# A change to a kernel

A Trainium2 kernel in raw Bass. Each change is traced through the code before it is run; then its result is given, and at the end why.

## The inputs

From the reference program:

~~~python
D_MODEL = 1024
BATCH = 1
SEQ = 512
DEPTH = 1
D_MIX = D_MODEL
D_S5 = D_MIX // 2
S5_GROUP = 16
N_S5_GROUPS = D_S5 // S5_GROUP
S5_STATE = 64
D_GDN = D_MIX - D_S5
GDN_HEAD_DIM = 128
N_GDN_HEADS = D_GDN // GDN_HEAD_DIM
CONV_WIDTH = 4
CHUNK = 64
D_IN = D_S5 + 4 * D_GDN + 2 * N_GDN_HEADS
N_EXPERT_GROUPS = 4
EXPERTS_PER_GROUP = 8
N_EXPERTS = N_EXPERT_GROUPS * EXPERTS_PER_GROUP
TOP_K_IN_GROUP = 2
D_EXPERT = D_MODEL // 4
N_MOD = 6
EPS = 1e-6
POOL_WIDTH = D_MODEL // 2
POOL_GROUPS = 4
POOL_GROUP_DIM = POOL_WIDTH // POOL_GROUPS
POOL_WINDOWS = (2, 4, 8, 16)
LRU_WIDTH = D_MODEL
LRU_HEADS = 16
LRU_HEAD_DIM = LRU_WIDTH // LRU_HEADS
RG_C = 8.0
IN_COLS = POOL_WIDTH + 2 * LRU_WIDTH + 2 * D_MODEL
N_GROUPS = 4
EXP_PER_GROUP = 4
N_EXP = N_GROUPS * EXP_PER_GROUP
TOP_K = 2
D_EXPERT_2 = D_MODEL // 2
_drawn_inputs = setup_inputs
def setup_inputs(seed=0):
    out = dict(first_inputs(seed))
    for name, value in second_inputs(seed + 1).items():
        if name != "x":
            out[name + "_2"] = value
    return out
def setup_inputs(seed=0):
    import zlib
    import numpy as np
    out = dict(_drawn_inputs(seed))
    spreads = {}
    factors = {'norm1_g': 4.548,
     'norm2_g': 3.514,
     'lam_re': 200.0,
     'lam_im': 3.611,
     'log_step': 3.437,
     's5_b_re': 6.56,
     's5_b_im': 21.31,
     's5_c_re': 4.607,
     's5_c_im': 21.588,
     'w_glu': 4.769,
     'b_glu': 55.818,
     'gdn_norm_g': 5.109,
     'norm1_g_2': 3.65,
     'pool_scale_2': 4.949,
     'conv_b_2': 2.999,
     'rg_b_r_2': 32.185,
     'rg_b_i_2': 8.0,
     'norm2_g_2': 2.743,
     'router_group_b_2': 5.149,
     'router_expert_b_2': 24.968,
     'norm_f_g_2': 22.9}
    for name, (base, spread) in spreads.items():
        noise = np.random.default_rng([zlib.crc32(name.encode()), seed]).standard_normal(out[name].shape)
        drawn = base * np.exp(spread * noise) if base else spread * noise
        out[name] = jnp.asarray(drawn.astype(out[name].dtype))
    for name, factor in factors.items():
        out[name] = (out[name] * factor).astype(out[name].dtype)
    return out
~~~

## The kernel

This version passes the check below. Parts that the changes do not touch are left out, as marked.

~~~python
from contextlib import ExitStack
import concourse.bass as bass
from concourse import mybir
F32 = mybir.dt.float32
I32 = mybir.dt.int32
U32 = mybir.dt.uint32
ALU = mybir.AluOpType
ACT = mybir.ActivationFunctionType
AX = mybir.AxisListType
P = 128
T = 512
NT = T // P
D = 1024
KD = D // P
HALF = 512
EPS = 1e-6
EXTRA = 13
LAST_SEM = 256
CH = 64
NH = 4
# ... lines 21 to 34 left out
GLU0 = 17
# ... lines 36 to 54 left out
        self.slots, self.early, self.router, self.bias, self.gu, self.dn, self.gate = slots, early, router, bias, gu, dn, gate
# ... lines 56 to 68 left out
        self.steps, self.last, self.ups, self.downs = [], [], [], []
# ... lines 70 to 74 left out
        self.last = [0] * len(self.units)
# ... lines 76 to 105 left out
        self.eng, self.sem, self.n = eng, sem, 0
# ... lines 107 to 110 left out
    def link(self, ins):
        self.eng.wait_ge(self.sem, self.mark(ins))
def at(ap, name):
    o = 0
    for n, k in COLS:
        if n == name:
            return ap[:, o:o + k]
        o += k
# ... lines 119 to 130 left out
def over(ap, k):
    return ap.unsqueeze(2).to_broadcast([ap.shape[0], ap.shape[1], k])
def rows_of(ap, k):
    return ap.unsqueeze(1).to_broadcast([ap.shape[0], k, ap.shape[1]])
class Stream:
# ... lines 136 to 150 left out
    def wait(self, pe, n):
        pe.wait_ge(self.m.w_ready[n % RING], self.loads(n))
    def free(self, ins, n):
        ins.then_inc(self.m.w_free[n % RING], 1)
    def wait_used(self, eng, n):
        eng.wait_ge(self.m.w_free[n % RING], self.frees(n))
def modulation_and_norm(nc, m, d, s5):
    with ExitStack() as ctx:
        sem = lambda name: ctx.enter_context(nc.semaphore(name))
# ... lines 160 to 166 left out
        junk = m.big[:, 7168:8192]
        b_rep = m.big[:, 10240:12288].rearrange("p (i r c) -> p i r c", i=NS5, r=2)
        a = m.big[:, 12288:14336].rearrange("p (r n) -> p r n", r=2)
        shift, scale = m.big[:, 6096:6104], m.big[:, 6104:6112]
        c_act = ctx.enter_context(nc.sbuf_tensor("c_act", [P, KD], F32))
        sc = ctx.enter_context(nc.sbuf_tensor("s5_sc", [P, 20, NS5], F32))
# ... lines 173 to 177 left out
        ps = ctx.enter_context(nc.psum_tensor("ada_ps", [P, 4, HALF], F32))
        tp = ctx.enter_context(nc.psum_tensor("s5_tp", [P, 2, HALF], F32))
        ap = ctx.enter_context(nc.psum_tensor("n1_ps", [P, 2, HALF], F32))
        par, const, c_done, cb_done = sem("a_par"), sem("a_const"), sem("a_cact"), sem("a_cbc")
# ... lines 182 to 186 left out
            (sem(f"n1_{n}") for n in ("sq", "inv", "root", "scaled", "cols", "scale", "tr", "out", "done"))
# ... lines 188 to 191 left out
        with nc.Block() as block:
# ... lines 193 to 200 left out
            def _(pool):
# ... lines 202 to 235 left out
                for r in range(4):
                    rows = slice(32 * r, 32 * r + 32)
                    for j in range(4):
                        to = s5.perm[rows, j, :].rearrange("p (g j h) -> p g j h", g=2, j=4)[:, :, j, :]
# ... lines 240 to 297 left out
            def _(dve):
                st = Steps(dve, own)
                tt, ts, stt = dve.tensor_tensor, dve.tensor_scalar, dve.scalar_tensor_tensor
# ... lines 301 to 508 left out
def token_mixer(nc, m, d, s5, g):
    with ExitStack() as ctx:
        sem = lambda name: ctx.enter_context(nc.semaphore(f"s5_{name}"))
        buf = m.spare.rearrange("p (n t) -> p n t", n=4)
        by_time = lambda ap: ap.rearrange("p (j n) -> p n j", j=4)
        ps = ctx.enter_context(nc.psum_tensor("s5_ps", [P, 8, HALF], F32))
        to_row, back, states, y_ps = ps[:, 4:8, :], ps[:, 4, :], ps[:, 5:7, :], ps[:, 7, :]
        mm, copied, term, conv, sil = (sem(n) for n in ("mm", "copied", "term", "conv", "sil"))
# ... lines 517 to 519 left out
        gel_mm, sig, yout = sem("gmm"), sem("sig"), sem("yout")
        angle, waves, act_own = sem("angle"), sem("waves"), sem("aown")
        partial = buf[:, 0, :]
        h4 = lambda ap: ap.rearrange("p (h n) -> p h n", h=NH)
        by_tile = lambda ap, n: ap.rearrange("p (t h n) -> p t h n", t=NT, h=NH)
        free, state = s5.c_pow[:].rearrange("p i r c -> p (i r c)"), s5.x[:]
        qk, cm, vn = by_tile(free[:, 0:1024], CH), free[:, 1024:2048].rearrange("p (b n) -> p b n", b=4), \
            free[:, 1024:2048].rearrange("p (b n) -> p b n", b=2)
        decay = free[:, 1024:1536].rearrange("p (b n) -> p b n", b=2)
        w_t = by_tile(s5.x[:].rearrange("p r n -> p (r n)"), CH)
        cos_at, sin_at = m.big[:, 10240:12288], m.big[:, 12288:14336]
        sq, length = cos_at.rearrange("p (b n) -> p b n", b=4), cos_at[:, 0:HALF]
        k_tail = cos_at.rearrange("p (t n) -> p t n", t=NT)
# ... lines 533 to 541 stand in the diff
        (AD, NAB, SP, G, BETA, GC, EGC, BG, DT, EKT, EA) = (g.col[:, n, :] for n in range(11))
        gates = m.gates[:].rearrange("p (t n) -> p t n", t=NT)
# ... lines 544 to 546 left out
        sqd, ssum, rec, root, lens, normed = (sem(n) for n in ("sqd", "ssum", "rec", "root", "lens", "normed"))
        grows, scores, diff, dec, egr, qd, x1, xi_ps, xi_ev = \
# ... lines 549 to 556 stand in the diff
            else:
                eng.wait_ge(mm, n // 4 * 3 + n % 4 + 1)
        with nc.Block() as block:
            @block.sync
            def _(sp):
                m.stream.load(sp, IN0 + RING, OUT0 + 2)
            @block.vector
            def _(dve):
                st = Steps(dve, own)
                tt, ts, stt = dve.tensor_tensor, dve.tensor_scalar, dve.scalar_tensor_tensor
# ... lines 567 to 569 left out
                def scan(q):
# ... lines 571 to 591 left out
                    tt(pairs(s5.x[:, 0, :])[:, :, 1:], late(b), late(e), ALU.subtract).then_inc(x_out, 1)
                    dve.wait_ge(x_out, 2 * q + 1)
                    st.link(tt(pairs(b), pairs(a), sn, ALU.mult))
                    st.link(tt(pairs(e), pairs(c), cs, ALU.mult))
# ... lines 596 to 602 stand in the diff
                    st.link(stt(o[:, 2:], z[:, :T - 2], w(1), o[:, 2:], ALU.mult, ALU.add))
                    stt(o[:, 3:], z[:, :T - 3], w(0), o[:, 3:], ALU.mult, ALU.add).then_inc(conv, 1)
                st.link(tt(s5.cos, rows_of(m.t_row[:, 0:P], NS5), over(s5.turn4[:], P), ALU.mult))
                st.link(dve.tensor_scalar(s5.sin, s5.cos, ROUND, -ROUND, ALU.add, ALU.add))
                tt(s5.cos, s5.cos, s5.sin, ALU.subtract).then_inc(angle, 1)
# ... lines 608 to 610 left out
                tt(v3(AD), gates[:, :, 0:4], rows_of(row_at(m.rows, "dt_bias"), NT), ALU.add).then_inc(gv, 1)
# ... lines 612 to 614 left out
                tt(eye_c, m.ident[:, 0:CH], m.ident[:, CH:P], ALU.add).then_inc(lvc, 1)
                dve.wait_ge(ga, 2)
                st.link(stt(SP, AD, 0.0, SP, ALU.max, ALU.add))
                st.link(tt(v3(G), v3(SP), rows_of(EA[:, 0:NH], NT), ALU.mult))
# ... lines 619 to 621 left out
                tt(DT, ps[:, 3, 16:32], GC, ALU.subtract).then_inc(gcd, 1)
                for r in range(2):
# ... lines 624 to 631 stand in the diff
                    if t >= 2:
                        dve.wait_ge(x1, t - 1)
                    for s in half:
                        st.link(tt(h4(decay[s, t % 2, :]), rows[s, :, s], over(GC[s, 4 * t:4 * t + 4], CH), ALU.subtract))
                    ts(decay[:, t % 2, :], decay[:, t % 2, :], 0.0, None, ALU.min).then_inc(diff, 1)
                def lower(t):
                    b, d4 = (5, 6) if t % 2 == 0 else (2, 3), h4(decay[:, t % 2, :])
                    dve.wait_ge(dec, t + 1)
                    dve.wait_ge(scores, t + 1)
                    st.link(tt(d4, d4, rows_of(upto_c, NH), ALU.mult))
                    st.link(tt(lt[:, t], h4(ps[:, b[0], 256:512]), d4, ALU.mult))
                    st.link(tt(qk[:, t], h4(ps[:, b[1], 0:256]), d4, ALU.mult))
                    st.link(tt(lt[:, t], lt[:, t], h4(ps[:, b[0], 0:256]), ALU.mult))
# ... lines 645 to 651 stand in the diff
                    if i >= 4:
                        dve.wait_ge(cx, i - 3)
                    tt(h4(cm[:, i % 4, :]), lt[:, t], rows_of(lvl(lv), NH), ALU.mult).then_inc(cmr, 1)
                def update(i):
# ... lines 656 to 658 left out
                    if lv < 5:
                        both = xx[:, t].rearrange("p x h n -> p (x h n)")
                        tt(both, both, b, ALU.subtract).then_inc(done, 1)
                    else:
                        tt(xx[:, t, 1], xx[:, t, 1], h4(b[:, 256:512]), ALU.subtract).then_inc(done, 1)
                        dve.wait_ge(done, i + 1)
# ... lines 665 to 686 stand in the diff
                        .then_inc(yout, 1)
                scan(0)
# ... lines 689 to 718 left out
                        mask(i + 3)
                    update(i)
# ... lines 721 to 753 stand in the diff
                    product_of(act, q)
                    act.activation(m.u_t[:, q, :].rearrange("p (j n) -> p j n", j=4),
                                   ps[:, q, :].rearrange("p (n j) -> p j n", j=4), ACT.Copy).then_inc(copied, 1)
                def rows_out(q):
                    act.wait_ge(to_rows, 4)
                    act.activation(m.u_t[:, q, :].rearrange("p (i n) -> p i n", i=4), to_row[:, :, q * P:(q + 1) * P], ACT.Copy)\
# ... lines 760 to 770 stand in the diff
                def back_out(q):
                    act.wait_ge(to_ch, q + 1)
                    act.activation(m.u_t[:, q, :], back, ACT.Copy).then_inc(ch, 1)
# ... lines 774 to 780 stand in the diff
                def decays(t):
                    act.wait_ge(diff, t + 1)
                    act.activation(decay[:, t % 2, :], decay[:, t % 2, :], ACT.Exp).then_inc(dec, 1)
# ... lines 784 to 786 left out
                def tokens_out(t):
                    act.wait_ge(vk, t + 1)
                    act.activation(v_tok[:, t, :], ps[:, 3, :], ACT.Copy).then_inc(vk_ev, 1)
                    act.activation(k_tok[:, t, :], ps[:, 7, :], ACT.Copy).then_inc(vk_ev, 1)
                    for h in range(NH):
                        n, c = slice(h * P, (h + 1) * P), 4 * t + h
# ... lines 793 to 801 stand in the diff
                act.wait_ge(gm, 1)
                act.activation(partial, ps[:, 3, :], ACT.Copy).then_inc(gp, 1)
                act.wait_ge(angle, 1)
                own.link(act.activation(s5.sin, s5.cos, ACT.Sin, scale=TWO_PI))
                channels_out(0)
                own.link(act.activation(s5.cos, s5.cos, ACT.Abs))
                act.activation(s5.cos, s5.cos, ACT.Sin, scale=-TWO_PI, bias=s5.half_pi[:]).then_inc(waves, 1)
                act.wait_ge(gev, 1)
                act.activation(v3(BETA), gates[:, :, 4:8], ACT.Sigmoid).then_inc(ga, 1)
# ... lines 811 to 814 left out
                act.activation(EA[:, 0:NH], row_at(m.rows, "a_log"), ACT.Exp).then_inc(ga, 1)
# ... lines 816 to 822 left out
                for q in range(4):
# ... lines 824 to 853 stand in the diff
                    length_of(n)
# ... lines 855 to 857 left out
                silu(8)
                silu(9)
                act.wait_ge(rec, 1)
                act.activation(length, length, ACT.Sqrt).then_inc(root, 1)
# ... lines 862 to 872 left out
                for t in range(NT):
                    act.wait_ge(xi_ps, t + 1)
                    act.activation(xx[:, t, 0], h4(ps[:, (4, 7, 5, 6)[t], 0:256]), ACT.Copy).then_inc(xi_ev, 1)
                act.wait_ge(copied, 8)
                for i, (lv, t) in enumerate(steps):
# ... lines 878 to 880 left out
                    act.activation(w_t[:, t], h4(ps[:, i % 3, 0:256]), ACT.Copy).then_inc(w_ev, 1)
                    if i in (4, 8, 12, 16):
                        tokens_out(i // 4 - 1)
# ... lines 884 to 913 stand in the diff
                    if 4 <= n < 16:
# ... lines 915 to 919 left out
                def product(n):
                    c, j = IN0 + n // 4, n % 4
                    w = m.ring[:, c % RING, :].rearrange("p (k n) -> p k n", k=KD)
                    if j == 0:
                        m.stream.wait(pe, c)
# ... lines 925 to 1000 left out
                def score(t):
                    ba, bb, bc = (4, 5, 6) if t % 2 == 0 else (7, 2, 3)
                    pe.wait_ge(normed, 8)
# ... lines 1004 to 1007 left out
                    for h in range(NH):
                        n, c = slice(h * P, (h + 1) * P), 4 * t + h
                        last = pe.matmul(ps[:, ba, n], G[:, c:c + 1].to_broadcast([P, P]), m.upto[:], start=True, stop=True)
                    last.then_inc(grows, 1)
                    for h in range(NH):
                        c = 4 * t + h
                        for s in half:
                            pe.matmul(ps[s, bb, h * CH:h * CH + CH], BETA[s, c:c + 1].to_broadcast([CH, CH]), m.ident[s, s],
# ... lines 1016 to 1025 stand in the diff
                    pe.wait_ge(egr, 4)
                    for h in range(NH):
                        for s in half:
                            last = pe.matmul(ps[s, (4, 7, 5, 6)[t], h * CH:h * CH + CH], xx[s, t, 1, h, :], m.ident[s, s],
                                             start=True, stop=True)
                    last.then_inc(xi_ps, 1)
                def first(i):
                    lv, t = steps[i]
                    pe.wait_ge(cmr, i + 1)
                    if i >= 3:
                        pe.wait_ge(w_ev, i - 2)
# ... lines 1037 to 1046 left out
                def second(i):
                    lv, t = steps[i]
                    pe.wait_ge(w_ev, i + 1)
                    if i >= 3:
                        pe.wait_ge(done, i - 2)
# ... lines 1052 to 1059 left out
                def turn_tokens(t):
                    if t:
                        pe.wait_ge(vk_ev, 6 * t)
                    pe.wait_ge(sil, 12)
# ... lines 1064 to 1079 stand in the diff
                            pe.matmul(ps[s, b, n], xx[s, t, 0, h, :], v_tok[s, t, n], start=True, stop=True)
                    for h in range(NH):
                        n = slice(h * P, (h + 1) * P)
# ... lines 1083 to 1139 stand in the diff
                last.then_inc(gm, 1)
                product(0)
# ... lines 1142 to 1194 left out
                for i in range(3):
                    first(i)
                for i in range(20):
                    second(i)
                    if i + 3 < 20:
# ... lines 1200 to 1216 stand in the diff
        sp.wait_ge(c.up, c.ups[c.last[n - NU]])
    src = c.gu[job] if isinstance(job, int) else c.gu[bass.ds(job, 1)].rearrange("o p n -> (o p) n")
# ... lines 1219 to 1230 left out
def mix_and_route(nc, m, c, chunk0, gate, scale, shift, g_src):
    NE, NG, EG, F, NR, NP = c.NE, c.NG, c.EG, c.F, c.NR, c.NP
    NL, NS = NG + NE, NP + EXTRA
    with ExitStack() as ctx:
        sem = lambda name: ctx.enter_context(nc.semaphore(f"{c.tag}r_{name}"))
        sb = lambda name, shape, dt=F32: ctx.enter_context(nc.sbuf_tensor(f"{c.tag}r_{name}", shape, dt))
        ps = ctx.enter_context(nc.psum_tensor(f"{c.tag}r_ps", [P, 8, HALF], F32))
        mm, sc, ev, kept, sq, inv, root = (sem(n) for n in ("mm", "sc", "ev", "kept", "sq", "inv", "root"))
# ... lines 1239 to 1247 left out
        if g_src is not None:
            scale = m.mods[:, 2 * D:3 * D]
# ... lines 1250 to 1253 left out
        slots, both, oh = sb("slots", [P, NT, NE]), sb("both", [P, NT, NE]), sb("oh", [P, NT, 2, NE])
# ... lines 1255 to 1265 left out
        col = sb("col", [NE, 8])
# ... lines 1267 to 1280 left out
        with nc.Block() as block:
# ... lines 1282 to 1401 left out
            def _(dve):
                st = Steps(dve, own)
                tt, ts, stt, red = dve.tensor_tensor, dve.tensor_scalar, dve.scalar_tensor_tensor, dve.tensor_reduce
# ... lines 1405 to 1416 left out
                def normed(t):
# ... lines 1418 to 1523 left out
def experts(nc, m, c):
    HV, NP, NJ, NX = c.HV, c.NP, len(c.steps), len(c.units)
    with ExitStack() as ctx:
        sem = lambda name: ctx.enter_context(nc.semaphore(f"{c.tag}x_{name}"))
        sb = lambda name, shape, dt=F32: ctx.enter_context(nc.sbuf_tensor(f"{c.tag}x_{name}", shape, dt))
        free = m.y_t[:].rearrange("p k n -> p (k n)").rearrange("p (b n) -> p b n", b=4)
        xg, ysb, xt = free[:, 0:2, :], free[:, 2:4, :], sb("xt", [P, KD, P])
        hs, h, ht = sb("hs", [P, 256]), sb("h", [P, 256]), sb("ht", [P, 2, P])
        ps = ctx.enter_context(nc.psum_tensor(f"{c.tag}x_ps", [P, 8, HALF], F32))
# ... lines 1533 to 1639 left out
                def silu(j):
                    up_done(act, j)
                    if j:
                        act.wait_ge(hr, j)
                    act.activation(hs[:], ps[:, 2 + j % 2, 0:256], ACT.Silu).then_inc(sl, 1)
# ... lines 1645 to 1711 left out
def overflow(nc, m, c):
    with ExitStack() as ctx:
        sem = lambda name: ctx.enter_context(nc.semaphore(f"{c.tag}o_{name}"))
        sb = lambda name, shape, dt=F32: ctx.enter_context(nc.sbuf_tensor(f"{c.tag}o_{name}", shape, dt))
# ... lines 1716 to 1720 left out
        idx, to, dest = sb("idx", [P, 1], U32), sb("to", [P, 1], U32), sb("dest", [P, 2], U32)
        ps = ctx.enter_context(nc.psum_tensor(f"{c.tag}o_ps", [P, 8, HALF], F32))
# ... lines 1723 to 1726 left out
        def tiles(eng, body, before=None):
# ... lines 1728 to 1827 left out
def combine_and_norm(nc, m, d, c, g_src, next_g, next0, final_out):
    with ExitStack() as ctx:
        sem = lambda name: ctx.enter_context(nc.semaphore(f"{c.tag}c_{name}"))
# ... lines 1831 to 1833 left out
        ps = ctx.enter_context(nc.psum_tensor(f"{c.tag}c_ps", [P, 4, HALF], F32))
        g_in, g_in2, done, own, sq, inv, root, fin = (sem(n) for n in ("g", "g2", "done", "own", "sq", "inv", "root", "fin"))
# ... lines 1836 to 1906 left out
                def root_of(t):
                    act.wait_ge(inv, t + 1)
                    act.activation(ms[:, 0, t:t + 1], ms[:, 0, t:t + 1], ACT.Sqrt).then_inc(root, 1)
# ... lines 1910 to 1961 left out
    s.lru, s.gate, s.pool, s.pool_y = tiles(0, 8), tiles(4096, 8), tiles(8192, 4), tiles(10240, 4)
# ... lines 1963 to 1969 left out
        sem = lambda name: ctx.enter_context(nc.semaphore(f"p2_{name}"))
        sb = lambda name, shape: ctx.enter_context(nc.sbuf_tensor(f"p2_{name}", shape, F32))
        pz = ctx.enter_context(nc.psum_tensor("p2_pz", [P, 4, HALF], F32))
        ps = ctx.enter_context(nc.psum_tensor("p2_ps", [P, 4, HALF], F32))
# ... lines 1974 to 1981 left out
        own, pown, zeroed, dense_r, conv, gmm, ra, aa, sq, mu_r, mu_q, pin, pmm, pev, ca, cv, cnt_r, xdone = \
# ... lines 1983 to 2156 left out
        sem = lambda name: ctx.enter_context(nc.semaphore(f"mg_{name}"))
        ps = ctx.enter_context(nc.psum_tensor("mg_ps", [P, 4, HALF], F32))
        sg = ctx.enter_context(nc.sbuf_tensor("mg_sg", [P, 2, 2, T], F32))
        mm, used, own, done, g_in = sem("mm"), sem("used"), sem("own"), sem("done"), [sem("g0"), sem("g1")]
# ... lines 2161 to 2220 left out
def moe(nc, m, d, c, chunk0, gate, scale, shift, g_src, then_g, next_g=None, next0=None, final_out=None):
# ... lines 2222 to 2225 left out
        c.over = keep("over", [1, 1 + EXTRA], I32)
# ... lines 2227 to 2235 left out
        sem = lambda name: ctx.enter_context(nc.semaphore(name))
# ... lines 2237 to 2248 left out
        m.par = sb("par", [P, NCOL])
        m.rows = sb("rows", [P, NROW])
        m.ident, m.ones, m.tri = sb("ident", [P, P]), sb("ones", [P, P]), sb("tri", [P, P])
# ... lines 2252 to 2269 left out
        m.stream = Stream(m, src)
# ... lines 2271 to 2287 left out
        m.y_t = m.a_t = sb("y_t", [P, KD, T])
# ... lines 2289 to 2320 left out
    col = lambda a, n: a.reshape(n, P).T
    chunks = lambda w, k, n: f(w.reshape(k, P, -1, n).transpose(2, 1, 0, 3).reshape(-1, P, k * n))
    state = lambda a: a.reshape(NS5, P).T
# ... lines 2324 to 2333 left out
        gdn_g=i["gdn_norm_g"][0].reshape(P, 1), lam_re=state(i["lam_re"][0]), lam_im=state(i["lam_im"][0]),
# ... lines 2335 to 2342 left out
    half = lambda w: w.reshape(16, D, 2, 256).transpose(0, 2, 1, 3).reshape(32, D, 256)
# ... lines 2344 to 2370 left out
~~~

## The check

Each version is built for the chip and then run in the instruction-level simulator with its race detector on. The run must end, and the outputs must be finite and agree with the reference within bounds. A version can fail by a data race, a semaphore race, a deadlock, NaN or inf, wrong values, a read of memory that it has not written, or a refusal by the build. The simulator fills memory that was never written with NaN and refuses most reads of bytes that still belong to an earlier tile.

## Change 1, to the kernel above

~~~diff
--- before.py
+++ after.py
@@ -533,9 +533,16 @@
         xx = sin_at.rearrange("p (t x h n) -> p t x h n", t=NT, x=2, h=NH)
         eg, lt = m.spare[:, 0:1024].rearrange("p (b n) -> p b n", b=2), by_tile(m.spare[:, 1024:2048], CH)
         k_tok, v_tok = m.y_t[:, 0:4, :], m.y_t[:, 4:8, :]
-        osq = free[:, 2048:2560].rearrange("p (h n) -> p h n", h=NH)
-        inv_len = decay[:, 0, 0:P]
-        tile_of = lambda first, t: m.qkv[:, first:first + 4, t * P:(t + 1) * P]
+        junk = free[:, 2048:2048 + P]
+        val_of = lambda t: m.qkv[:, 8:12, t * P:(t + 1) * P]
+        both = m.qkv[:, 0:8, :].rearrange("p k n -> p (k n)").rearrange("p (h t n) -> p h t n", h=NH, t=NT)
+        outer = both.rearrange("p h t (x c) -> p h t x c", x=4)[:, :, :, 0:4:3, :]
+        tap_sum = lambda n: m.qkv[:, 8 + n % 2, :] if n < 8 else m.qkv[:, n, :]
+        o_tok = sin_at[:, 0:1024].rearrange("p (b n) -> p b n", b=2)
+        def channels(n, ap=None):
+            if ap is None:
+                return both[:, n, :, CH:3 * CH] if n < 4 else outer[:, n - 4]
+            return ap.rearrange("p (t n) -> p t n", t=NT) if n < 4 else ap.rearrange("p (t a c) -> p t a c", t=NT, a=2)
         lvl = lambda n: m.level[:, n, 0:CH]
         upto_c, eye_c = m.level[:, 0, CH:P], m.level[:, 1, CH:P]
         half = [slice(0, CH), slice(CH, P)]
@@ -549,8 +556,8 @@
             (sem(n) for n in ("grows", "scores", "diff", "dec", "egr", "qd", "x1", "xips", "xiev"))
         cmr, cx, w_ev, upd, done, zs = (sem(n) for n in ("cmr", "cx", "wev", "upd", "done", "zs"))
         vk, vk_ev, xs, vals, val_ev = (sem(n) for n in ("vk", "vkev", "xs", "vals", "valev"))
-        vp, vn_r, so, s_r, oo, o_ev, o_sq, yz = (sem(n) for n in ("vp", "vnr", "so", "sr", "oo", "oev", "osq", "yz"))
-        osum, orec, oroot, obc, fin = (sem(n) for n in ("osum", "orec", "oroot", "obc", "fin"))
+        vp, vn_r, so, s_r, oo, o_ev, o_sq, o_q = (sem(n) for n in ("vp", "vnr", "so", "sr", "oo", "oev", "osq", "oq"))
+        orec, oroot, o_n, o_tr, fin = (sem(n) for n in ("orec", "oroot", "on", "otr", "fin"))
         def product_of(eng, n):
             if n % 4 == 3:
                 m.stream.wait_used(eng, IN0 + n // 4)
@@ -596,7 +603,7 @@
                     tt(pairs(s5.x[:, 1, :])[:, :, 1:], late(b), late(e), ALU.add).then_inc(x_out, 1)
                     dve.wait_ge(x_out, 2 * q + 2)
                 def convolve(n):
-                    o, z = m.qkv[:, n, :], ps[:, n % 4, :]
+                    o, z = tap_sum(n), ps[:, n % 4, :]
                     w = lambda k: taps[:, 4 * n + k:4 * n + k + 1]
                     dve.wait_ge(term, n + 1)
                     st.link(stt(o[:, 1:], z[:, :T - 1], w(2), o[:, 1:], ALU.mult, ALU.add))
@@ -624,8 +631,12 @@
                     st.link(dve.memset(pairs(s5.x[:, r, :])[:, :, 0], 0.0))
                 def normalise(n):
                     dve.wait_ge(lens, n + 1)
-                    q = m.qkv[:, n, :]
-                    stt(q, q, P ** -0.5 if n < 4 else 1.0, ps[:, 4 + n % 4, :], ALU.mult, ALU.mult).then_inc(normed, 1)
+                    q, by = channels(n), channels(n, ps[:, 4 + n % 4, :])
+                    if n < 4:
+                        stt(q, q, P ** -0.5, by, ALU.mult, ALU.mult).then_inc(normed, 1)
+                    else:
+                        tt(q[:, :, 0, :], q[:, :, 0, :], by[:, :, 0, :], ALU.mult)
+                        tt(q[:, :, 1, :], q[:, :, 1, :], by[:, :, 1, :], ALU.mult).then_inc(normed, 1)
                 def bounded(t):
                     rows = h4(ps[:, 4 + 3 * (t % 2), :])
                     dve.wait_ge(grows, t + 1)
@@ -645,7 +656,7 @@
                     st.link(tt(xx[:, t, 1], lt[:, t], rows_of(lvl(0), NH), ALU.mult))
                     tt(xx[:, t, 1], rows_of(eye_c, NH), xx[:, t, 1], ALU.subtract).then_inc(x1, 1)
                     dve.wait_ge(egr, t + 1)
-                    q = tile_of(0, t)
+                    q = both[:, :, t, CH:3 * CH]
                     tt(q, q, h4(eg[:, t % 2, :]), ALU.mult).then_inc(qd, 1)
                 def mask(i):
                     lv, t = steps[i]
@@ -665,22 +676,22 @@
                         c = slice(4 * t, 4 * t + 4)
                         st.link(tt(xx[:, t, 0], xx[:, t, 1], over(BETA[:, c], CH), ALU.mult))
                         tt(xx[:, t, 1], xx[:, t, 1], over(BG[:, c], CH), ALU.mult).then_inc(xs, 1)
-                def gate(c):
-                    t, col = c // 2, slice(CH * c, CH * c + CH)
-                    dve.wait_ge(o_sq, c + 1)
-                    y = m.y_t[:, 4:8, col]
-                    stt(y, y, at(m.par, "gdn_g"), m.z_t[:, :, col], ALU.mult, ALU.mult).then_inc(yz, 1)
                 def inverse_length(t):
-                    dve.wait_ge(osum, t + 1)
-                    if t:
-                        dve.wait_ge(obc, t)
-                    st.link(ts(inv_len, ps[:, 6, 0:P], 1.0 / P, EPS, ALU.mult, ALU.add))
-                    dve.reciprocal(inv_len, inv_len).then_inc(orec, 1)
-                def finish(t):
-                    dve.wait_ge(obc, t + 1)
-                    dve.wait_ge(yz, 2 * t + 2)
-                    y = m.y_t[:, 4:8, t * P:(t + 1) * P]
-                    tt(y, y, h4(ps[:, 7, :]), ALU.mult).then_inc(fin, 1)
+                    c = slice(4 * t, 4 * t + 4)
+                    dve.wait_ge(o_sq, 4 * t + 4)
+                    st.link(ts(NAB[:, c], AD[:, c], 1.0 / P, EPS, ALU.mult, ALU.add))
+                    dve.reciprocal(NAB[:, c], NAB[:, c]).then_inc(orec, 1)
+                def shorten(t):
+                    o = h4(o_tok[:, t % 2, :])
+                    dve.wait_ge(oroot, t + 1)
+                    tt(o, o, over(NAB[:, 4 * t:4 * t + 4], P), ALU.mult).then_inc(o_n, 1)
+                def gate(t):
+                    dve.wait_ge(o_tr, t + 1)
+                    dve.wait_ge(zs, 4)
+                    for a in range(2):
+                        col = slice(t * P + CH * a, t * P + CH * a + CH)
+                        stt(m.y_t[:, 4:8, col], h4(ps[:, 7, :])[:, :, CH * (1 - a):CH * (2 - a)], at(m.par, "gdn_g"), m.z_t[:, :, col],
+                            ALU.mult, ALU.mult).then_inc(fin, 1)
                 def scan_out(q):
                     dve.wait_ge(sig, q + 1)
                     tt(m.y_t[:, q, :].rearrange("p (n j) -> p n j", j=4), by_time(m.u_t[:, q, :]), by_time(buf[:, q, :]), ALU.mult)\
@@ -721,33 +732,42 @@
                 for c in range(8):
                     t, a = c // 2, c % 2
                     s = half[a]
+                    o = half[1 - a]
                     if c >= 2:
                         dve.wait_ge(oo, c - 1)
                     if c == 0:
-                        dve.wait_ge(val_ev, 8)
-                        dve.tensor_copy(h4(vn[s, 0, :]), tile_of(8, 0)[s]).then_inc(vn_r, 1)
+                        dve.wait_ge(val_ev, 2)
+                        dve.tensor_copy(h4(vn[s, 0, :]), val_of(0)[s]).then_inc(vn_r, 1)
                         dve.wait_ge(so, 1)
                         dve.tensor_copy(state[:, 1, :], ps[:, 1, :]).then_inc(s_r, 1)
                     else:
                         dve.wait_ge(vp, c)
-                        tt(h4(vn[s, c % 2, :]), tile_of(8, t)[s], h4(ps[s, 0, :]), ALU.subtract).then_inc(vn_r, 1)
+                        dve.wait_ge(val_ev, 2 * t + 2)
+                        tt(h4(vn[s, c % 2, :]), val_of(t)[s], h4(ps[s, 2 + c % 2, :]), ALU.subtract).then_inc(vn_r, 1)
                     if 0 < c < 7:
                         dve.wait_ge(s_r, c)
-                        dve.wait_ge(oo, c)
                         st.link(tt(h4(state[:, (c + 1) % 2, :]), h4(state[:, c % 2, :]), over(g.gl[:, a, 4 * t:4 * t + 4], P), ALU.mult))
                         dve.wait_ge(so, c + 1)
                         tt(state[:, (c + 1) % 2, :], state[:, (c + 1) % 2, :], ps[:, 1, :], ALU.add).then_inc(s_r, 1)
-                    if c:
-                        gate(c - 1)
+                    dve.wait_ge(oo, c + 1)
+                    if c == 0:
+                        dve.tensor_copy(o_tok[o, 0, :], ps[o, 0, :]).then_inc(o_ev, 1)
+                    else:
+                        dve.wait_ge(o_q, c)
+                        tt(o_tok[o, t % 2, :], o_tok[o, t % 2, :], ps[o, 0, :], ALU.add).then_inc(o_ev, 1)
                     if c in (2, 4, 6):
                         inverse_length(c // 2 - 1)
                     if c in (3, 5, 7):
-                        finish((c - 3) // 2)
-                        scan_out((c - 3) // 2)
-                gate(7)
+                        shorten((c - 3) // 2)
+                    if c in (4, 6):
+                        gate(c // 2 - 2)
+                        scan_out(c // 2 - 2)
+                gate(2)
                 inverse_length(3)
+                scan_out(2)
+                shorten(3)
                 scan_out(3)
-                finish(3)
+                gate(3)
             @block.scalar
             def _(act):
                 def channels_out(q):
@@ -760,11 +780,14 @@
                        .then_inc(rows, 1)
                 def last_tap(n):
                     product_of(act, 4 + n)
-                    act.activation(m.qkv[:, n, :], ps[:, n % 4, :], ACT.Copy, scale=at(m.par, "conv_w")[:, 4 * n + 3:4 * n + 4])\
+                    if 2 <= n < 10:
+                        act.wait_ge(sil, n - 1)
+                    act.activation(tap_sum(n), ps[:, n % 4, :], ACT.Copy, scale=at(m.par, "conv_w")[:, 4 * n + 3:4 * n + 4])\
                        .then_inc(term, 1)
                 def silu(n):
                     act.wait_ge(conv, n + 1)
-                    act.activation(m.qkv[:, n, :], m.qkv[:, n, :], ACT.Silu).then_inc(sil, 1)
+                    to, o = (channels(n), channels(n, tap_sum(n))) if n < 8 else (tap_sum(n), tap_sum(n))
+                    act.activation(to, o, ACT.Silu).then_inc(sil, 1)
                 def gelu(q):
                     act.wait_ge(y_mm, q + 1)
                     act.activation(m.u_t[:, q, :], y_ps, ACT.Gelu_apprx_tanh).then_inc(gel, 1)
@@ -774,7 +797,7 @@
                 def length_of(n):
                     if n >= 4:
                         act.wait_ge(ssum, n - 3)
-                    act.activation(sq[:, n % 4, :], m.qkv[:, n, :], ACT.Square).then_inc(sqd, 1)
+                    act.activation(channels(n, sq[:, n % 4, :]), channels(n), ACT.Square).then_inc(sqd, 1)
                 def z_out(n):
                     product_of(act, 16 + n)
                     act.activation(m.z_t[:, n, :], ps[:, n % 2, :], ACT.Copy).then_inc(copied, 1)
@@ -793,9 +816,9 @@
                         act.activation(k_tail[:, t, n], ps[:, 7, n], ACT.Copy, scale=EKT[:, c:c + 1]).then_inc(vk_ev, 1)
                 def values_out(t):
                     act.wait_ge(vals, t + 1)
-                    b = 4 * (t % 2)
-                    act.activation(tile_of(8, t), h4(ps[:, b, :]), ACT.Copy).then_inc(val_ev, 1)
-                    act.activation(tile_of(4, t).rearrange("p h (a c) -> p a h c", a=2),
+                    b = 4 * min(t, 1)
+                    act.activation(val_of(t), h4(ps[:, b, :]), ACT.Copy).then_inc(val_ev, 1)
+                    act.activation(outer[:, :, t].rearrange("p h a c -> p a h c"),
                                    ps[:, b + 1:b + 3, 0:256].rearrange("p a (h c) -> p a h c", h=NH), ACT.Copy).then_inc(val_ev, 1)
                 own = Steps(act, act_own)
                 own.link(act.activation(s5.half_pi[:], m.ones[:, 0:1], ACT.Copy, scale=TWO_PI / 4))
@@ -824,30 +847,30 @@
                     rows_out(q)
                 last_tap(0)
                 last_tap(1)
+                silu(0)
                 last_tap(2)
-                silu(0)
                 gelu(0)
+                silu(1)
                 last_tap(3)
                 back_out(0)
+                silu(2)
                 last_tap(4)
-                silu(1)
-                silu(2)
                 gelu(1)
+                back_out(1)
+                silu(3)
                 last_tap(5)
-                back_out(1)
+                silu(4)
                 last_tap(6)
                 gelu(2)
-                silu(3)
-                silu(4)
+                back_out(2)
+                silu(5)
                 last_tap(7)
-                back_out(2)
+                gelu(3)
+                silu(6)
                 last_tap(8)
-                gelu(3)
-                silu(5)
+                silu(7)
                 last_tap(9)
                 back_out(3)
-                silu(6)
-                silu(7)
                 act.wait_ge(sil, 8)
                 act.wait_ge(x_out, 8)
                 for n in range(4):
@@ -884,30 +907,41 @@
                     if i in (6, 10, 14, 18):
                         z = m.z_t[:, i // 4 - 1, :]
                         act.activation(z, z, ACT.Silu).then_inc(zs, 1)
-                for t in range(NT):
-                    values_out(t)
-                act.wait_ge(zs, 4)
+                def square(t):
+                    act.wait_ge(o_ev, 2 * t + 2)
+                    for h in range(NH):
+                        c = 4 * t + h
+                        if c:
+                            act.wait_ge(o_sq, c)
+                        act.activation(junk, o_tok[:, t % 2, h * P:(h + 1) * P], ACT.Square, accum_out=AD[:, c:c + 1]).then_inc(o_sq, 1)
+                def root_of(t):
+                    act.wait_ge(orec, t + 1)
+                    act.activation(NAB[:, 4 * t:4 * t + 4], NAB[:, 4 * t:4 * t + 4], ACT.Sqrt).then_inc(oroot, 1)
+                def sigmoid(q):
+                    if q == 3:
+                        m.stream.wait_used(act, GLU0)
+                    else:
+                        act.wait_ge(gel_mm, q + 1)
+                    act.activation(buf[:, q, :], ps[:, 4 + q % 2, :], ACT.Sigmoid, bias=at(m.par, "b_glu")[:, q:q + 1])\
+                       .then_inc(sig, 1)
+                values_out(0)
+                values_out(1)
                 for c in range(8):
-                    t, col = c // 2, slice(CH * c, CH * c + CH)
-                    act.wait_ge(oo, c + 1)
-                    act.activation(m.y_t[:, 4:8, col], h4(ps[:, 2 + c % 2, 0:256]), ACT.Copy).then_inc(o_ev, 1)
-                    act.wait_ge(o_ev, c + 1)
-                    if c >= 2 and c % 2 == 0:
-                        act.wait_ge(osum, t)
-                    act.activation(osq[:, :, CH * (c % 2):CH * (c % 2) + CH], m.y_t[:, 4:8, col], ACT.Square).then_inc(o_sq, 1)
+                    t, s = c // 2, half[1 - c % 2]
+                    if c in (1, 2):
+                        values_out(c + 1)
+                    if c:
+                        act.wait_ge(vp, c)
+                        if c >= 4:
+                            act.wait_ge(o_tr, t - 1)
+                        act.activation(o_tok[s, t % 2, :], ps[s, 2 + c % 2, :], ACT.Copy).then_inc(o_q, 1)
+                    if c % 2:
+                        square(t)
                     if c in (2, 4, 6):
-                        act.wait_ge(orec, t)
-                        act.activation(inv_len, inv_len, ACT.Sqrt).then_inc(oroot, 1)
-                    if c in (1, 3, 5, 7):
-                        q = c // 2
-                        if q == 3:
-                            m.stream.wait_used(act, GLU0)
-                        else:
-                            act.wait_ge(gel_mm, q + 1)
-                        act.activation(buf[:, q, :], ps[:, 4 + q % 2, :], ACT.Sigmoid, bias=at(m.par, "b_glu")[:, q:q + 1])\
-                           .then_inc(sig, 1)
-                act.wait_ge(orec, 4)
-                act.activation(inv_len, inv_len, ACT.Sqrt).then_inc(oroot, 1)
+                        root_of(c // 2 - 1)
+                    if c in (3, 4, 5, 6):
+                        sigmoid(c - 3)
+                root_of(3)
             @block.tensor
             def _(pe):
                 def bank_free(n):
@@ -1016,10 +1050,9 @@
                                       start=True, stop=True)
                     for h in range(NH):
                         for a in range(2):
-                            col = slice(t * P + CH * a, t * P + CH * a + CH)
-                            k = m.qkv[:, 4 + h, col]
+                            k, q = both[:, h, t, 192 * a:192 * a + CH], both[:, h, t, CH * (a + 1):CH * (a + 2)]
                             pe.matmul(ps[half[a], bb, 256 + h * CH:256 + h * CH + CH], k, k, start=True, stop=True)
-                            last = pe.matmul(ps[half[a], bc, h * CH:h * CH + CH], k, m.qkv[:, h, col], start=True, stop=True)
+                            last = pe.matmul(ps[half[a], bc, h * CH:h * CH + CH], k, q, start=True, stop=True)
                     last.then_inc(scores, 1)
                 def turn_x(t):
                     pe.wait_ge(x1, 4)
@@ -1064,16 +1097,19 @@
                     for h in range(NH):
                         n = slice(h * P, (h + 1) * P)
                         pe.transpose(ps[:, 3, n], m.qkv[:, 8 + h, t * P:(t + 1) * P], m.ident[:])
-                        last = pe.transpose(ps[:, 7, n], m.qkv[:, 4 + h, t * P:(t + 1) * P], m.ident[:])
+                        for a in range(2):
+                            last = pe.matmul(ps[half[a], 7, n], both[:, h, t, 192 * a:192 * a + CH], m.ident[:], start=True, stop=True)
                     last.then_inc(vk, 1)
                 def values(t):
                     pe.wait_ge(xs, t + 1)
                     pe.wait_ge(vk_ev, 24)
-                    pe.wait_ge(w_ev, 20)
-                    pe.wait_ge(done, 20)
-                    if t >= 2:
-                        pe.wait_ge(val_ev, 2 * t - 2)
-                    b = 4 * (t % 2)
+                    if t == 0:
+                        pe.wait_ge(w_ev, 20)
+                    elif t == 1:
+                        pe.wait_ge(done, 20)
+                    else:
+                        pe.wait_ge(val_ev, 2 * t)
+                    b = 4 * min(t, 1)
                     for h in range(NH):
                         n = slice(h * P, (h + 1) * P)
                         for s in half:
@@ -1083,57 +1119,55 @@
                         for a, s in enumerate(half):
                             last = pe.matmul(ps[:, b + 1 + a, h * CH:h * CH + CH], k_tok[s, t, n], xx[s, t, 1, h, :], start=True, stop=True)
                     last.then_inc(vals, 1)
-                def glu(q, lo, hi):
+                def glu(lo, hi):
                     w = m.ring[:, GLU0 % RING, 0:2048].rearrange("p (k n) -> p k n", k=4)
-                    if lo == 0:
-                        m.stream.wait(pe, GLU0)
-                        if q >= 2:
+                    for n in range(lo, hi):
+                        q, k = n // 4, n % 4
+                        if n == 0:
+                            m.stream.wait(pe, GLU0)
+                            pe.wait_ge(val_ev, 8)
+                        if q >= 2 and k == 0:
                             pe.wait_ge(sig, q - 1)
-                    for k in range(lo, hi):
                         last = pe.matmul(ps[:, 4 + q % 2, :], w[:, k, q * P:(q + 1) * P], m.u_t[:, k, :], start=(k == 0), stop=(k == 3))
-                    if hi == 4 and q == 3:
-                        m.stream.free(last, GLU0)
-                    elif hi == 4:
-                        last.then_inc(gel_mm, 1)
-                def carry(c):
-                    t, a, s = c // 2, c % 2, half[c % 2]
-                    now = state[:, c % 2, :]
-                    if c:
-                        pe.wait_ge(s_r, c)
-                        for h in range(NH):
-                            n = slice(h * P, (h + 1) * P)
-                            last = pe.matmul(ps[s, 0, n], tile_of(4, t)[:, h, s], now[:, n], start=True, stop=True)
-                        last.then_inc(vp, 1)
-                    glu(c // 2, 2 * (c % 2), 2 * (c % 2) + 2)
+                        if n == 15:
+                            m.stream.free(last, GLU0)
+                        elif k == 3:
+                            last.then_inc(gel_mm, 1)
+                def recall(c):
+                    t, a = c // 2, c % 2
+                    pe.wait_ge(s_r, c)
+                    pe.wait_ge(val_ev, 2 * t + 2)
+                    if c >= 3:
+                        pe.wait_ge(o_q, c - 2)
+                    for h in range(NH):
+                        n = slice(h * P, (h + 1) * P)
+                        last = pe.matmul(ps[:, 2 + c % 2, n], both[:, h, t, P * a:P * a + P], state[:, c % 2, n], start=True, stop=True)
+                    last.then_inc(vp, 1)
+                def learn(c):
+                    t, s = c // 2, half[c % 2]
                     pe.wait_ge(vn_r, c + 1)
-                    if c < 7:
-                        for h in range(NH):
-                            n = slice(h * P, (h + 1) * P)
-                            last = pe.matmul(ps[:, 1, n], k_tail[s, t, n], vn[s, c % 2, n], start=True, stop=True)
-                        last.then_inc(so, 1)
+                    for h in range(NH):
+                        n = slice(h * P, (h + 1) * P)
+                        last = pe.matmul(ps[:, 1, n], k_tail[s, t, n], vn[s, c % 2, n], start=True, stop=True)
+                    last.then_inc(so, 1)
+                def attend(c):
+                    t, s, o = c // 2, half[c % 2], half[1 - c % 2]
+                    pe.wait_ge(vn_r, c + 1)
+                    pe.wait_ge(val_ev, 1)
                     if c >= 2:
                         pe.wait_ge(o_ev, c - 1)
                     for h in range(NH):
-                        n, o = slice(h * P, (h + 1) * P), slice(h * CH, h * CH + CH)
-                        if c:
-                            pe.matmul(ps[:, 2 + c % 2, o], now[:, n], m.qkv[:, h, CH * c:CH * c + CH], start=True, stop=False)
-                        last = pe.matmul(ps[:, 2 + c % 2, o], vn[s, c % 2, n], qk[s, t, h, :], start=(c == 0), stop=True)
+                        n = slice(h * P, (h + 1) * P)
+                        last = pe.matmul(ps[o, 0, n], qk[s, t, h, :], vn[s, c % 2, n], start=True, stop=True)
                     last.then_inc(oo, 1)
-                def sum_tile(t):
-                    pe.wait_ge(o_sq, 2 * t + 2)
+                def turn_out(t):
+                    pe.wait_ge(o_n, t + 1)
                     if t:
-                        pe.wait_ge(orec, t)
+                        pe.wait_ge(fin, 2 * t)
                     for h in range(NH):
-                        last = pe.matmul(ps[32 * h:32 * h + 32, 6, 0:P], m.strip[:, 31:63], osq[:, h, :], start=True, stop=True)
-                    last.then_inc(osum, 1)
-                def spread_tile(t):
-                    pe.wait_ge(oroot, t + 1)
-                    if t:
-                        pe.wait_ge(fin, t)
-                    for h in range(NH):
-                        last = pe.matmul(ps[:, 7, h * P:(h + 1) * P], m.ident[:, 32 * h:32 * h + 1].to_broadcast([P, P]), inv_len,
-                                         start=True, stop=True)
-                    last.then_inc(obc, 1)
+                        n = slice(h * P, (h + 1) * P)
+                        last = pe.transpose(ps[:, 7, n], o_tok[:, t % 2, n], m.ident[:])
+                    last.then_inc(o_tr, 1)
                 for k in range(KD):
                     o = slice(32 * (k % 4), 32 * (k % 4) + 32)
                     last = pe.matmul(ps[o, 3, :], s5.w_pad[:, k, :], m.a_t[:, k, :], start=(k < 4), stop=(k >= 4))
@@ -1200,17 +1234,28 @@
                         first(i + 3)
                     if i % 4 == 2 and i < 16:
                         turn_tokens(i // 4)
-                for t in range(NT):
-                    values(t)
-                pe.wait_ge(val_ev, 8)
-                for c in range(8):
-                    carry(c)
-                    if c in (2, 4, 6):
-                        sum_tile(c // 2 - 1)
-                    if c in (3, 5, 7):
-                        spread_tile((c - 3) // 2)
-                sum_tile(3)
-                spread_tile(3)
+                values(0)
+                values(1)
+                pe.wait_ge(val_ev, 2)
+                learn(0)
+                values(2)
+                attend(0)
+                recall(1)
+                learn(1)
+                attend(1)
+                for c in range(2, 8):
+                    recall(c)
+                    if c == 2:
+                        values(3)
+                    elif c < 7:
+                        glu(4 * c - 12, 4 * c - 8)
+                    if c < 7:
+                        learn(c)
+                    attend(c)
+                    if c in (4, 6):
+                        turn_out(c // 2 - 2)
+                turn_out(2)
+                turn_out(3)
 def load_up(sp, m, c, n, job):
     s = c.slot(n)
     if n >= NU:
~~~

### Trace

1. Hunks in order.
- Names: `osq`, `inv_len`, `tile_of` go. `junk`, `val_of`, `both`, `outer`, `tap_sum`, `o_tok`, `channels` come.
- Semaphores: `yz`, `osum`, `obc` go; `o_q`, `o_n`, `o_tr` come. The count is unchanged.
- `convolve`, `last_tap`, `silu`: tap sums move to `m.qkv` rows 8 and 9.
- `normalise`, `length_of`, `lower`, `score`, `turn_tokens`: q and k are read in the new layout.
- `inverse_length`, `shorten`, `gate`: the output norm is done by token in `AD`/`NAB`.
- DVE chunk loop: new waits and `o_ev` on DVE.
- ACT: `silu` order; `values_out` banks; `square`, `root_of`, `sigmoid`.
- PE: `values`, `glu`, `recall`, `learn`, `attend`, `turn_out` and their order.

2. Layout. Eight rows of 512 split as `(h t n)` with h=4, t=4 give n=256. `channels` puts q in 64:192, and `0:4:3` of four 64-blocks puts k in 0:64 and 192:256. `recall` takes `P * a:P * a + P`: for a=0 it is [k0,q0], for a=1 it is [q1,k1]. So k·state lands in `half[a]` and q·state in `half[1-a]`, as DVE (`ps[s, ...]`) and ACT (`half[1 - c % 2]`) read them. `score` uses `192 * a` and `CH * (a + 1)`: 0, 192 and 64, 128. They agree.

3. Do the tap sums collide? Rows 8 and 9 alternate. `last_tap(2)` waits `sil` 1, and `silu(0)` stands before it on ACT. `last_tap(5)` waits 4, with `silu(3)` before it; `last_tap(9)` waits 8, with `silu(7)` before it. `silu(n)` waits `conv` n+1, so the sum is complete when it is read. The writes of `silu(3)` into rows 6 and 7 hit no tap sum, since those sit in 8 and 9. For n=8 and 9 `tap_sum` gives the rows themselves.

4. Could the moved `silu` calls lock ACT against DVE? `gelu(3)` now precedes `last_tap(8)`, so `scan(3)` must not follow `convolve(8)` on DVE. The DVE order lies in left-out lines, and so does the allocation of `m.qkv`. Neither can be settled here.

5. `normalise` for n≥4: the first `tt` has no increment, the second has `.then_inc(normed, 1)`. Does the count cover both? They write disjoint blocks, so neither reads the other. The Trainium skill's PSUM page calls the VectorE queue strict FIFO, and its VectorE page says the next operation starts after the pipe empties. The later increment therefore follows the first write. Each has one PSUM input only.

6. `values` banks. t=0 uses 0,1,2; later tiles use 4,5,6. `values(0)` waits `w_ev` 20, and `first` output is read from `ps[:, i % 3, 0:256]`. `values(1)` waits `done` 20. Bank numbers in `second` are left out, but banks 0–2 and, for tokens, 3 and 7 are taken in the same loop. `values(2)` waits `val_ev` 4 and `values(3)` waits 6, each the full evacuation of banks 4–6. `values_out` overwrites the k blocks only after `vals`, which follows every PE read of k in PE order.

7. First trips. PE: `values(0)`, `values(1)`, wait `val_ev` 2, `learn(0)`. DVE gives `vn_r` 1 after `val_ev` 2, then waits `so` 1, which `learn(0)` gives. `values(2)` waits `val_ev` 4 from ACT's `values_out(1)`. `attend(0)` writes bank 0 rows 64:128 and DVE copies to `o_tok`, `o_ev` 1. `recall(1)` waits `s_r` 1. ACT at c=1 takes `vals` 3, already issued, then `vp` 1, and gives `o_q` 1. DVE adds, `o_ev` 2, and `square(0)` runs. No cycle.

8. Does `o_tok` overwrite live `xx`? `o_tok` buffers 0 and 1 are the bytes of `xx[:, 0]` and `xx[:, 1]`. DVE's first write waits `oo` 1, after `values(0)` and `values(1)` in PE order; ACT's first writes wait `vp`, later still.

9. Middle trip, c=4. ACT waits `vp` 4 and `o_tr` 1 before writing buffer 0 again. `turn_out(0)` follows `attend(4)` on PE and needs `o_n` 1, from `shorten(0)` at DVE c=3, which needs `oroot` 1 from ACT c=2. `attend(4)` needs `vn_r` 5 and `o_ev` 3; neither needs `o_q` 4. `glu(4, 8)` is q=1, with no `sig` wait. DVE's `o_q` 4 follows, then `inverse_length(1)` (`o_sq` 8, from c=3), `gate(0)` and `scan_out(0)` (`sig` 1, c=3). `root_of(1)` waits `orec` 2, issued after `o_ev` 5. It moves.

10. Last trips. At c=6 `glu(12, 16)` waits `sig` 2, given at ACT c=4; `turn_out(1)` waits `o_n` 2 and `fin` 2, where `gate(0)` gave two. `recall(7)` needs `s_r` 7, which DVE c=6 gives. `attend(7)`, then `turn_out(2)` with `o_n` 3 and `fin` 4. DVE: `gate(2)`, `inverse_length(3)` on `o_sq` 16, `scan_out(2)`, `shorten(3)` on `oroot` 4. `turn_out(3)` waits `fin` 6, from `gate(2)`. `scan_out(3)` and `gate(3)` end it.

11. Removed wait `oo` c before the state update. DVE writes `state[:, (c + 1) % 2]`, for c≥2 last read on PE by `recall(c - 1)`; DVE has waited `vp` c at c. That covers it. For `vn`, `oo` c-1 covers `attend(c - 2)`, and `learn(c - 2)` precedes that.

12. PSUM collisions. Bank 2+c%2 is read by DVE in one half and ACT in the other at once. The skill's PSUM page says different quadrants of a bank run clean. `recall(c)` rewrites the bank after `o_q` c-2, and after DVE's read through `s_r` c. In bank 0, `attend(c)` waits `vn_r` c+1, which follows `o_ev` c on DVE. Bank 1: `learn(c)` follows DVE's prior read the same way. Banks 4 and 5 for `glu` wait `val_ev` 8, then `sig`. Bank 7: `fin`.

13. Values. `attend` gives [query, v] from `qk` as [key, query]. `square` sums 128 value channels by `accum_out`; each reuse of `junk` waits the previous `o_sq`. The 1/P, EPS, reciprocal and square root make the inverse norm. After the transpose `gate` reads `CH * (1 - a)`, undoing the swapped halves, and `gdn_g` is per partition, now the value channel. The local `both` in `update` does not reach `lower`.

14. Weighing: no fault appears in the printed lines. The riskiest new access is the rewrite of `o_tok` buffer 0 at c=4, closed by `act.wait_ge(o_tr, t - 1)`. What remains open is the unseen DVE order against the moved `silu` and `gelu` calls. The forecast is a pass, with a deadlock the likeliest alternative.

Verdict before the run: it passes the check (chance of passing: 81 in 100).

### Result

The version passed the check. It also gave the right result on a Trainium2 chip.

## Why change 1 passed

A near version deadlocked:

~~~text
DeadlockException: Deadlock detected!
simulate(): machine quiescent with 36 timeline(s) still parked — deadlock:
  core 0 I-1501: parked on SemWait { wait: SyncWait { sync_type: semaphore, id: 234, ant_name: Some("s5_so"), wait_mode: sem_ge_imm, wait_value: Some(3), wait_reg: None }, receive_overhead_ns: 7 }
  core 0 I-1877: parked on SemWait { wait: SyncWait { sync_type: semaphore, id: 230, ant_name: Some("s5_vals"), wait_mode: sem_ge_imm, wait_value: Some(4), wait_reg: None }, receive_overhead_ns: 8 }
[cut]
~~~

From that version to this one:

~~~diff
--- before.py
+++ after.py
@@ -1246,5 +1246,8 @@
                 for c in range(2, 8):
                     recall(c)
-                    glu((0, 2, 4, 8, 12, 15)[c - 2], (2, 4, 8, 12, 15, 16)[c - 2])
+                    if c == 2:
+                        values(3)
+                    elif c < 7:
+                        glu(4 * c - 12, 4 * c - 8)
                     if c < 7:
                         learn(c)
~~~

The easiest place to break is the placing of `values(3)` inside PE's chunk loop. At n=0 `glu` has `pe.wait_ge(val_ev, 8)`, and `values_out` adds two per tile, so all four tiles must be produced and evacuated first. PE issues `values(3)` at `if c == 2:` after its wait for `val_ev` 6. ACT meets `values_out(3)` at its own c=2 (`vals` 4) and brings `val_ev` to 8. Only at c=3 does `glu(4 * c - 12, 4 * c - 8)` begin at n=0.

The near version has no `values(3)` at all and calls `glu(0, 2)` at c=2. `vals` stops at 3, so ACT parks on `s5_vals` 4, as I-1877 shows. `val_ev` stops at 6, so PE likely parks in `glu` before `learn(2)`; its line is not among the printed ones. The third `so` therefore never comes, and the DVE wait `dve.wait_ge(so, c + 1)` at c=2 parks, which is I-1501 on `s5_so` 3.

The rule comes from the code: a queue that runs in order cannot pass a wait whose increments no issued instruction gives. The message confirms both values.

The trace in hindsight. No step's conclusion is false here. Step 5 gives a weaker reason than it states: the same VectorE page says that the drain is no data-visibility fence and that a next operation which is not held starts earlier. Steps 6, 7, 9 and 10 carry the result: the `values` waits of 4 and 6, the first trips, and the trips at c=4 and c=6 recount correctly.

The trace's weak place is coverage. It never sets `values(3)` at PE c=2 against `val_ev` 8 in `glu` at c=3. Step 12 names that wait for the banks only, step 7 stops before it, and step 14 ranks the reuse of `o_tok` as the riskiest access.

Steps 4 and 6 rested partly on left-out lines: the DVE order against the moved `gelu` and `silu` calls, and the banks in `second`. The simulator pass settles both for the checker, and the chip gave the right result.

To carry over. When a producer call is moved into a loop beside a consumer that waits for the full count, count every producer call issued and check that the last one, with its evacuation on the other engine, can come before that wait on the queue.
